# A change to a kernel

A Trainium2 kernel in raw Bass. Each change is traced through the code before it is run; then its result is given, and at the end why.

## The inputs

From the reference program:

~~~python
D_MODEL = 1024
BATCH = 1
SEQ = 512
DEPTH = 1
DEC_BATCH = 8
DEC_SEQ = 4
PAST_LEN = 1024
PAGE_SIZE = 128
HEAD_DIM = 64
NSA_WIDTH = 3 * D_MODEL // 4
NSA_HEADS = NSA_WIDTH // HEAD_DIM
NSA_GROUPS = 2
NSA_HPG = NSA_HEADS // NSA_GROUPS
CMP_LEN = 32
CMP_STRIDE = 16
CMP_HID = 64
SLC_BLOCK = 64
N_SELECT = 16
WINDOW = 512
Q_BLOCK = 64
FORCE_SCORE = 1e4
RWKV_WIDTH = 3 * D_MODEL // 4
RWKV_HEAD_DIM = 64
RWKV_HEADS = RWKV_WIDTH // RWKV_HEAD_DIM
DECAY_LORA = 64
ICL_LORA = 64
GATE_LORA = 128
RWKV_SPLITS = (RWKV_WIDTH, RWKV_WIDTH, RWKV_WIDTH, DECAY_LORA, ICL_LORA, GATE_LORA)
RWKV_PROJ = 3 * RWKV_WIDTH + DECAY_LORA + ICL_LORA + GATE_LORA
GN_EPS = 64e-5
MEM_TOKENS = 256
MEM_HEADS = 4
MEM_WIDTH = D_MODEL // 2
MEM_HEAD_DIM = MEM_WIDTH // MEM_HEADS
N_BRANCHES = 3
D_FF = ((-(-8 * D_MODEL // 3) + 255) // 256) * 256
NSA_KV_COLS = 3 * 2 * NSA_GROUPS * HEAD_DIM
RMS_EPS = 1e-6
kernel_name = 'nsa_rwkv7_memory_hybrid_step'
~~~

The reference program's inputs, by name, type and shape:

~~~text
x_prompt: float32 [1, 512, 1024]
x_sample: float32 [8, 4, 1024]
cache_cmp_k: float32 [1, 80, 128, 2, 64]
cache_cmp_v: float32 [1, 80, 128, 2, 64]
cache_slc_k: float32 [1, 80, 128, 2, 64]
cache_slc_v: float32 [1, 80, 128, 2, 64]
cache_win_k: float32 [1, 8, 512, 2, 64]
cache_win_v: float32 [1, 8, 512, 2, 64]
state_rwkv_shift: float32 [1, 8, 2560]
state_rwkv_wkv: float32 [1, 8, 12, 64, 64]
cache_mem_k: float32 [1, 8, 256, 4, 128]
cache_mem_v: float32 [1, 8, 256, 4, 128]
page_table: int32 [8, 8]
mem_prompt: float32 [1, 256, 1024]
attn_norm: float32 [1, 1024]
w_in: float32 [1, 1024, 7716]
cmp_pe_k: float32 [1, 32, 64]
cmp_w1_k: float32 [1, 2048, 64]
cmp_b1_k: float32 [1, 64]
cmp_w2_k: float32 [1, 64, 64]
cmp_pe_v: float32 [1, 32, 64]
cmp_w1_v: float32 [1, 2048, 64]
cmp_b1_v: float32 [1, 64]
cmp_w2_v: float32 [1, 64, 64]
rwkv_mu: float32 [1, 2560]
rwkv_w0: float32 [1, 768]
rwkv_w2: float32 [1, 64, 768]
rwkv_a0: float32 [1, 768]
rwkv_a2: float32 [1, 64, 768]
rwkv_g2: float32 [1, 128, 768]
rwkv_kk: float32 [1, 768]
rwkv_ka: float32 [1, 768]
rwkv_rk: float32 [1, 12, 64]
rwkv_ln_g: float32 [1, 768]
rwkv_ln_b: float32 [1, 768]
mem_norm: float32 [1, 1024]
w_mem_kv: float32 [1, 1024, 1024]
w_o_nsa: float32 [1, 768, 1024]
w_o_rwkv: float32 [1, 768, 1024]
w_o_mem: float32 [1, 512, 1024]
w_out: float32 [1, 1024, 1024]
ffn_norm: float32 [1, 1024]
w_gate: float32 [1, 1024, 2816]
w_up: float32 [1, 1024, 2816]
w_down: float32 [1, 2816, 1024]
final_norm: float32 [1024]
~~~

## The kernel

This version passes the check below. Parts that the changes do not touch are left out, as marked.

~~~python
import numpy as np
from contextlib import ExitStack
import concourse.bass as bass
from concourse import mybir
F32 = mybir.dt.float32
I32 = mybir.dt.int32
BF16 = mybir.dt.bfloat16
ALU = mybir.AluOpType
ACT = mybir.ActivationFunctionType
AX = mybir.AxisListType.X
P = 128
D = 1024
# ... lines 13 to 20 left out
MEM_H, MEM_T = 4, 256
PAST, PAGE = 1024, 128
NPG = PAST // PAGE
N_PHYS = NB * NPG * 5 // 4
WIN = 512
# ... lines 26 to 37 left out
T_Q, T_KV, T_MQ, N_IN = 0, 6, 12, 16
# ... lines 39 to 54 left out
def _segments():
    at = 0
    for name, n in (("ident", P), ("causal", P), ("cmpmask", QT * NC_P), ("cmp01", QT * NC_P),
# ... lines 58 to 61 left out
        SEG[name] = (at, at + n)
        at += n
    return at
N_CONST = _segments()
def constants():
    c = np.zeros((P, N_CONST), np.float32)
    def put(name, a):
# ... lines 69 to 71 left out
        assert a.shape[1] == hi - lo, (name, a.shape)
# ... lines 73 to 117 left out
def layout(i):
    f = lambda n: np.asarray(i[n])
    w = f("w_in")[0]
    at = np.cumsum([0, 768, 768, 36, 2560, 512, 3072])
    wq, wkv, wgn, wr, wmq, wmg = (w[:, a:b] for a, b in zip(at[:-1], at[1:]))
# ... lines 123 to 151 left out
    return {
# ... lines 153 to 159 left out
        "page_table": f("page_table").reshape(1, NB * NPG),
        "win_kT": f("cache_win_k")[0].reshape(NB, WIN, P).transpose(0, 2, 1),
        "win_v": f("cache_win_v")[0].reshape(NB, WIN, P),
        "mem_kT": f("cache_mem_k")[0].transpose(0, 3, 2, 1),
        "mem_v": f("cache_mem_v")[0].reshape(NB, MEM_T, MEM_H * P),
# ... lines 165 to 190 left out
def results(r):
# ... lines 192 to 198 left out
    mkv = r["mem_kv"].reshape(1, 1, MEM_T, 2, MEM_H, P)
# ... lines 200 to 211 left out
        self.engine, self.sem, self.n = engine, sem, 0
    def __call__(self, instruction):
        instruction.then_inc(self.sem, 1)
        self.n += 1
        self.engine.wait_ge(self.sem, self.n)
def program(nc, A):
    with ExitStack() as ctx:
        def sb(name, shape, dt=F32):
            return ctx.enter_context(nc.sbuf_tensor("sb_" + name, shape, dt))
        def sem(name):
            return ctx.enter_context(nc.semaphore(name))
        acc = [ctx.enter_context(nc.psum_tensor(f"acc{n}", [P, 2, 512], F32)) for n in range(4)]
        cst = sb("cst", [P, N_CONST])
        vec = sb("vec", [P, N_VEC])
        wgn = sb("wgn", [P, KT, 36])
        ring = sb("ring", [P, RING, D])
        onsaT = sb("onsaT", [P, HPG, T])
        omemT = sb("omemT", [P, MEM_H, T])
        gates_tm = sb("gates_tm", [P, QT + 1, 36])
        gates_s = sb("gates_s", [P, TS])
        stat = sb("stat", [P, 24])
        page_ids = sb("page_ids", [1, NB * NPG], I32)
        work = sb("work", [P, KT * T + 35200])
        at = [0]
        def region(start, *shape):
            if start is None:
                start = at[0]
            n = int(np.prod(shape))
            at[0] = start + n
            assert at[0] <= 35200, at[0]
            ap = work[:, KT * T + start:KT * T + start + n]
            names = "abcd"[:len(shape)]
            if len(shape) == 1:
                return ap
            return ap.rearrange(f"p ({' '.join(names)}) -> p {' '.join(names)}",
                                **dict(zip(names[1:], shape[1:])))
        def const(name, rows=P):
            lo, hi = SEG[name]
            return cst[0:rows, lo:hi]
        def v(name, k, n=1):
            return vec[:, VEC[name] + k:VEC[name] + k + n]
        ident = const("ident")
        LO, HI = slice(0, HALF_T), slice(HALF_T, T)
        hT = region(-KT * T, KT, T)
        qT = region(0, 6, T)
        kvT = region(None, 6, T)
        mqT = region(None, 4, T)
        in_all = region(0, N_IN, T)
        att0 = at[0]
        v_tm = region(None, 2, QT + 1, P)
        smp0 = at[0]
        mkT = region(None, MEM_H, MEM_T)
        mem_tm = region(None, 2, D)
        PROB_AT = at[0]
        bf_ident = region(PROB_AT + 2 * T, P // 2).bitcast(BF16)
# ... lines 267 to 274 stand in the diff
        b1 = region(None, 1)
        w2 = region(None, HD)
        att1 = at[0]
        hid = region(att1, NG, TS)
        kcT = region(None, TS)
        vc = region(None, P)
        c_shift = region(None, NG, HPG, NC_P)
        c_prob = region(None, HPG, NG, 32)
        c_probT = region(None, HPG // 2, P)
        moved_at = at[0]
        assert at[0] <= att1 + 3390
        om = omemT[:].rearrange("p h t -> p (h t)")
# ... lines 287 to 292 stand in the diff
        k_apart = region(-KT * T, 2, 4096)[:, :, 0:3 * NPG * P].rearrange("p b (n k c) -> p b n k c", k=3, c=P)
        k_pages = [region(smp1, 2, NPG, 3, P), k_apart]
        K_BUF, KEYS_IN = (0, 0, 1, 0), (2 * (NPG + 1) * 16, 4 * (NPG + 1) * 16, 2 * (NPG + 2) * 16, (5 * NPG + 4) * 16)
        spare = smp1 + 7168 + 2 * CMP // 2 * P
        k_win = [region(smp1 + 6144, 2, WIN)] * 2 + [region(spare + n * 2 * WIN, 2, WIN) for n in range(2)]
        v_slc = [ring[:, 0:4, :].rearrange("p b (n c) -> p b n c", c=P), region(smp0, 4, NPG, P)]
        v_win = [[ring[:, 4, b * WIN:(b + 1) * WIN].rearrange("p (n c) -> p n c", c=P) for b in range(2)]
                 + [region(3072 - KT * T + b * WIN, WIN // P, P) for b in range(2)],
                 [region(smp0 + 4096 + b * WIN, WIN // P, P) for b in range(4)]]
        hid_s = region(smp0 + 6144, NG, 2, NC_S)
        kc_s = region(None, 2, NC_S)
        assert at[0] <= smp1
        vc_s = region(T_CK * T, NB, P)
        assert at[0] <= T_SK * T
        sprobT = region(None, NG, 14, P)
        o_rows = region(None, 2, 6, HD)
        assert at[0] <= att0
        W0, WN0, C0 = 0, WIN, WIN + 2 * TS
        N0, S0, S_END = C0 + NC_S, C0 + NC_S + TS, C0 + NC_S + TS + PAST
        assert att1 + 3390 == att1 + NG * S_END
        scores = region(att1, 2, NG, S_END)
        score1 = att1 + NG * S_END
        A_CONV, A_SMALL, A_VC, A_KC = 0, P + 1, 2 * P, 2 * P
        IMP_AT, DVE_OUT = ((1, 0), (2, 1)), (0, 1, 2, 4, 5)
        segment = lambda name, n: cst[:, SEG[name][0]:SEG[name][0] + n]
        q_rows = cst[:, SEG["reset"][0] + 6 * TS:SEG["reset"][0] + 6 * TS + NB * 32].rearrange("p (b n) -> p b n", b=NB)
        new_k = segment("reset", 2 * TS).rearrange("p (k t) -> p k t", k=2)
        new_mq = cst[:, SEG["reset"][0] + 2 * TS:SEG["reset"][0] + 6 * TS].rearrange("p (h t) -> p h t", h=MEM_H)
        grep = segment("gram_p", 3 * HPG * TS).rearrange("p (n t) -> p n t", t=TS)
        imp = wgn[:].rearrange("p k c -> p (k c)")[:, 0:NG * 130].rearrange("p (g n) -> p g n", g=NG)
        o_gated = [o_rows[:, h].rearrange("p a b -> p (a b)")[:, 0:288].rearrange("p (s x) -> p s x", s=3) for h in range(2)]
        mem_at = [-KT * T + b * D for b in (0, 1, 2, 4, 5)] + [smp1 + b * D for b in (7, 8, 9, 10, 0, 1, 2, 3, 4, 5, 6)]
        mem_k = [[region(a, MEM_H, MEM_T) for a in mem_at[8 * h:8 * h + 4]] for h in range(2)]
        mem_v = [[region(a, 2, MEM_H * P) for a in mem_at[8 * h + 4:8 * h + 8]] for h in range(2)]
        mem_q = region(2048, 2, 4, MEM_H, 32)
        mem_p = region(score1 - 2048, 2, MEM_T)
        mem_pT = region(None, 2, 2, P)
        mem_o = region(None, 2, MEM_H * P)
        rwT = region(0, N_RW, T)
        rT, kT, vT = rwT[:, R_R:R_R + PAIRS], rwT[:, R_K:R_K + PAIRS], rwT[:, R_V:R_V + PAIRS]
        zT = region(None, PAIRS, T)
        R_BT = at[0]
        bT = region(None, PAIRS, T)
        bonusT = region(None, PAIRS, T)
        scan0 = at[0]
        kkT = region(scan0, PAIRS, T)
        tmp = region(None, 10, T)
        lw_w = region(None, 6 * P)
        shift9 = region(None, 20, NB)
        shift_now = region(None, 20, 1 + NB)
        mu1 = region(None, N_RW)
        ka1 = region(None, PAIRS)
        at_memT = at[0]
        gd_sig = region(32800, T)
        lw_g = region(None, 6 * P)
        assert at[0] == 34112
# ... lines 349 to 353 left out
        assert at[0] <= 32800
# ... lines 355 to 357 left out
        assert at[0] <= scan0 + PAIRS * T
# ... lines 359 to 364 left out
        assert at[0] <= scan0 + 16 * T
# ... lines 366 to 368 left out
        assert at[0] <= scan0 + PAIRS * T
# ... lines 370 to 373 left out
        assert at[0] <= smp1
        h_moved = [region(moved_at, 2, KT // 2, HALF_T), region(32800, KT // 2, HALF_T)]
        gn_slot = [const("reset"), region(32192, T)]
        assert moved_at + 2 * KT // 2 * HALF_T <= 32192 and at[0] <= 32800
# ... lines 378 to 393 left out
        S = region(None, PAIRS, C)
        w_s = region(None, PAIRS, C)
        assert at[0] <= 32800
        S_s = region(R_V * T, NB, PAIRS, C)
        S_out = region(scan0, PAIRS, NB, C)
        assert at[0] <= smp1 + 7168
# ... lines 400 to 403 left out
        at[0] += P
        assert at[0] <= att0
        yT = region(smp0, PAIRS, T)
        G = 3 * T
        assert at[0] + 2 * G <= smp1
        SIG_AT = (at[0], at[0] + G, score1, score1 + G, -KT * T, -KT * T + G, smp1, smp1 + G)
        SIG_GROUP = (0, 1, 2, 2, 3, 3, 4, 4)
        sig = [region(a, 3, T) for a in SIG_AT]
        assert SIG_AT[5] + G <= 4 * D - KT * T and SIG_AT[6] + G <= smp1 + 3 * D and SIG_AT[3] + G <= 35200
# ... lines 413 to 421 left out
        assert at[0] <= smp0 + KT * T
        m_sums = region(SIG_AT[0], 3, KT // 2, HALF_T)
        assert at[0] <= SIG_AT[1] + G
        n_sums = region(smp1 + 3264, 3, HPG // 2, HALF_T)
        kept_m = region(None, 2, 2, HALF_T)
        assert at[0] <= smp1 + 7 * D
# ... lines 428 to 458 left out
        spilled, sig_in = [sem("spilled0"), sem("spilled1")], [sem(f"sig_in{n}") for n in range(5)]
# ... lines 460 to 463 left out
        k_in, v_in, mk_in, mv_in = map(two, ("k_in", "v_in", "mk_in", "mv_in"))
# ... lines 465 to 467 left out
        sq_done, v_late = sem("sq_done"), sem("v_late")
# ... lines 469 to 471 left out
        ms_norm, ms_ft = sem("ms_norm"), sem("ms_ft")
        last_keys_in, LAST_KEYS = sig_in[SIG_GROUP[-1]], 16 * NPG
# ... lines 474 to 476 left out
        cs_mm, cs_shift, cs_exp, cs_prob, cs_turn, cs_copied, cs_out, cs_o = map(
            sem, ("cs_mm", "cs_shift", "cs_exp", "cs_prob", "cs_turn", "cs_copied", "cs_out", "cs_o"))
# ... lines 479 to 497 left out
        x_at = [*x_in[0:2], *mk_in, *mv_in, v_late, out_stored]
# ... lines 499 to 514 left out
        N_FILL = N_IN + 3 * KT
# ... lines 516 to 547 left out
        assert PLANNED[0] == STEPS7
# ... lines 549 to 572 left out
        def _(sp):
            def load(n, s, wait=None):
                if wait is not None:
                    sp.wait_ge(slot_used, wait)
                sp.dma_start(ring[:, s, :], A["w_stream"][n]).then_inc(w_in_slot[s], 16)
            def stream(first, last):
# ... lines 579 to 587 left out
                if rounds > 0:
                    with sp.Fori(n // RING, n // RING + rounds) as i:
                        for s in range(RING):
                            sp.wait_ge(slot_used, (i - 1) * RING + s + 1)
                            sp.dma_start(ring[:, s, :], A["w_stream"][bass.ds(i * RING + s, 1)]
# ... lines 593 to 597 left out
            for k in range(1, KT, 2):
                sp.dma_start(xT[:, k, :], A["x_T"][:, k, :]).then_inc(x_at[k], 16)
            for s in range(1, RING):
                load(s, s)
            stream(RING, S_IN + RING)
            def page(n):
                return sp.value_load(page_ids[0:1, n:n + 1], min_val=0, max_val=N_PHYS - 1)
            def pages_of(p, b):
                return [page((2 * p + b) * NPG + n) for n in range(NPG)]
            def page_keys(p, b, ids, first=0, last=NPG):
                for n in range(first, last):
                    sp.dma_start(k_pages[K_BUF[p]][:, b, n].rearrange("p k c -> p (k c)"),
                                 A["pages"][bass.ds(ids[n], 1), :, 0:3, :].rearrange("a p k c -> p (a k c)"))\
                      .then_inc(k_in[K_BUF[p]], 16)
            def window_keys(p):
                for b in range(2):
                    sp.dma_start(k_win[p][:, b, :], A["win_kT"][2 * p + b]).then_inc(k_in[K_BUF[p] if p < 3 else 1], 16)
            F_APART = 2 * (PAIRS - 1)
            for f in range(N_FILL):
                n = f - N_IN
                to = (qm_out[:, f] if f < T_KV else A["kvT"][f - T_KV] if f < T_MQ else
                      qm_out[:, f - 6] if f < N_IN else gates_out[n // 3, :, n % 3, :])
                if f < F_APART:
                    load(S_IN + f + RING, (S_IN + f) % RING, S_IN + f + 1)
                sp.wait_ge(fill_dve, f // 2 * 3 + (2 if f % 2 else 3))
                if f % 2:
                    sp.wait_ge(fill_act, f // 2 * 4 + 4)
                sp.dma_start(to, filled(f // 2)[:, f % 2, :]).then_inc(spilled[f % 2], 16)
                if f % 2 and f >= F_APART:
                    for x, groups in ((1, 1), (0, 4)):
                        if S_IN + f - x + RING < S_MERGE:
                            sp.wait_ge(fill_mm, 6 * (f // 2 + 1) + groups)
                            load(S_IN + f - x + RING, (S_IN + f - x) % RING, S_IN + f - x + 1)
                if f == N_FILL - 6:
                    sp.wait_ge(consts_in, 48)
                    sp.wait_ge(rows_mm, 1)
                    sp.wait_ge(wkv_stored, 32)
                    ids = pages_of(0, 0), pages_of(0, 1)
                    page_keys(0, 0, ids[0], 0, 5)
                elif f == N_FILL - 5:
                    page_keys(0, 0, ids[0], 5)
                    page_keys(0, 1, ids[1], 0, 2)
                elif f == N_FILL - 4:
                    page_keys(0, 1, ids[1], 2)
                elif f == N_FILL - 3:
                    window_keys(0)
            for n in range(2):
                sp.wait_ge(spilled[n], 16 * N_FILL // 2)
            def memory_keys(h, b):
                sp.dma_start(mem_k[h][b], A["mem_kT"][4 * h + b]).then_inc(mk_in[h], 16)
            def memory_values(h, b):
                sp.dma_start(mem_v[h][b], A["mem_v"][4 * h + b].rearrange("(k p) c -> p k c", p=P)).then_inc(mv_in[h], 16)
            page_keys(2, 0, pages_of(2, 0))
            window_keys(2)
            window_keys(3)
            ids = pages_of(1, 0), pages_of(1, 1)
            sp.wait_ge(ss_mm, 2)
            sp.wait_ge(sw_mm, 1)
# ... lines 656 to 667 stand in the diff
                      .then_inc(v_late, 16)
            late_values(0)
            sp.wait_ge(ss_mm, 4)
            page_keys(3, 0, ids_last[0])
            sp.wait_ge(ss_mm, 6)
            sp.wait_ge(sw_mm, 3)
            for b in range(4):
                memory_keys(0, b)
            memory_values(0, 0)
            sp.wait_ge(k_in[0], KEYS_IN[3])
            late_values(1)
            sp.wait_ge(su_mm, 4)
            for b in range(1, 4):
                memory_values(0, b)
            sp.wait_ge(sw_mm, 4)
            memory_keys(1, 0)
            sp.wait_ge(ss_mm, 8)
            for b in range(1, 4):
                memory_keys(1, b)
            for b in range(4):
                memory_values(1, b)
            sp.wait_ge(so_mm, 2)
            for n in range(S_MERGE, S_OUT):
                if n == S_MERGE + 2:
                    sp.wait_ge(st_mm, 8)
                width = MERGE_KS[MERGE_PLAN[(n - S_MERGE) % len(MERGE_PLAN)][0]] * P
                sp.wait_ge(slot_used, n - RING + 1)
                sp.dma_start(ring[:, n % RING, 0:width], A["w_stream"][n][:, 0:width]).then_inc(w_in_slot[n % RING], 16)
            stream(S_OUT, N_SLOTS)
            for b in range(2):
                for j in range(0, KT, 2):
                    sp.wait_ge(hf_done, KT + b * KT + j + 2)
                    cols = slice(b * HALF_T, (b + 1) * HALF_T)
                    sp.dma_start(A["yT"][:, j:j + 2, cols], x1T[:, j:j + 2, cols]).then_inc(out_stored, 16)
            sp.wait_ge(out_stored, 16 * (KT + 1))
        @block.gpsimd
        def _(pool):
            def fill_sums(u):
                slots = [S_IN + 2 * u + x for x in range(2)]
                a, b = (ring[:, n % RING, :].rearrange("p (k c) -> p k c", c=P) for n in slots)
                s1, s2, s4 = fill_s
                for n in slots:
                    pool.wait_ge(w_in_slot[n % RING], 16 * (n // RING + 1))
                if u:
                    pool.wait_ge(fill_mm, 6 * u - 4)
                pool.tensor_tensor(s1, b[:, 0::2], b[:, 1::2], ALU.add).then_inc(fill_w, 1)
                pool.wait_ge(fill_w, W_FILL + 4 * u + 1)
                pool.tensor_tensor(b[:, 0::2], a[:, 0::2], b[:, 0::2], ALU.subtract).then_inc(fill_w, 1)
                if u:
                    pool.wait_ge(fill_mm, 6 * u - 3)
                pool.tensor_tensor(s2, s1, a[:, 0::2], ALU.subtract).then_inc(fill_w, 1)
                pool.wait_ge(fill_w, W_FILL + 4 * u + 3)
                if u:
                    pool.wait_ge(fill_mm, 6 * u - 2)
# ... lines 722 to 738 left out
            store(pool.dma_start(A["win_v_out"][:, 0:WIN - NQ, :], A["win_v"][:, NQ:WIN, :]))
# ... lines 740 to 785 left out
            for n in range(2):
                pool.wait_ge(spilled[n], 16 * N_IN // 2)
            pool.dma_start(kvT[:, 0:2, 0:TP], A["kvT"][0:2, :, 0:TP].rearrange("n p t -> p n t")).then_inc(kv_in, 16)
            pool.dma_start(kvT[:, 0:2, TP:T], A["cmp_pe"]).then_inc(kv_in, 16)
            pool.dma_start(kvT[:, 2:6], A["kvT"][2:6].rearrange("n p t -> p n t")).then_inc(in_back, 16)
            pool.dma_start(qT, qm_out[:, 0:6]).then_inc(in_back, 16)
            pool.wait_ge(o_mm, NCH + 1)
            for g in range(2):
                pool.dma_start(w1[g * HD:(g + 1) * HD].rearrange("p a c h -> p a (c h)"), A["cmp_w1"]).then_inc(cmp_in, 16)
            pool.dma_start(b1, A["cmp_b1"]).then_inc(cmp_in, 16)
            pool.dma_start(w2, A["cmp_w2"]).then_inc(cmp_in, 16)
            pool.wait_ge(gates_stored, 16)
            for g in range(NG):
                pool.dma_start(grep[g * HD:(g + 1) * HD].rearrange("p n t -> p (n t)"),
                               bc(gate_rows[g * 18:(g + 1) * 18].rearrange("n t -> (n t)"), 0, HD)).then_inc(cmp_in, 16)
            for i in range(PAIRS):
                pool.wait_ge(wkv_sum, i + 1)
                pool.tensor_tensor(S_out[:, i], S_out[:, i], bc(pend[:, i, NCH:], 2, C), ALU.mult).then_inc(wkv_done, 1)
            pool.wait_ge(wkv_done, PAIRS)
            pool.dma_start(A["wkv_s"], S_out).then_inc(wkv_stored, 16)
            pool.dma_start(mqT, qm_out[:, 6:10]).then_inc(in_back, 16)
            fill_sums(LATE)
            pool.wait_ge(wkv_stored, 32)
            for i in range(PAIRS):
                pool.wait_ge(gn_done, i + 1)
                pool.dma_start(rwkv_out[:, i], zT[:, i, :]).then_inc(y_stored, 16)
                if i == PAIRS - 2:
                    fill_sums(MOVED)
            pool.wait_ge(cp_mm, 1)
            pool.dma_start(w1_two.rearrange("p a c h -> p a (c h)"), A["cmp_w1_two"]).then_inc(cmp_in, 16)
            pool.wait_ge(y_stored, 16 * (PAIRS + 1))
            pool.wait_ge(in_back, 48)
            pool.dma_start(mem_tm, A["mem_kv"].rearrange("(n p) d -> p n d", p=P)).then_inc(in_back, 16)
            fill_sums(MOVED + 1)
            pool.wait_ge(rows_done, 3)
            own(pool.memset(q_rows, 0.0))
            pool.tensor_copy(q_rows[:, :, 0:HPG * NQ].rearrange("p b (r q) -> p b r q", q=NQ),
                             qT[:, :, TP:T].rearrange("p r (b q) -> p b r q", q=NQ))
            pool.tensor_copy(new_k, in_all[:, T_SK:T_WK + 1:T_WK - T_SK, TP:T])
            pool.tensor_copy(new_mq, mqT[:, :, TP:T]).then_inc(sq_done, 1)
            fill_sums(MOVED + 2)
            pool.wait_ge(sq_done, 1)
            pool.dma_start(A["win_kT_out"][:, :, WIN - NQ:WIN].rearrange("b p q -> p b q"),
                           new_k[:, 1, :].rearrange("p (b q) -> p b q", q=NQ)).then_inc(wkv_stored, 16)
            for b in range(NB):
                pool.dma_start(A["win_v_out"][b, WIN - NQ:WIN, :], v_tm[b * NQ:(b + 1) * NQ, 1, QT, :])\
                    .then_inc(wkv_stored, 16)
            pool.wait_ge(wkv_stored, 16 * (NB + 3))
            def page(b, n):
                return pool.value_load(page_ids[0:1, b * NPG + n:b * NPG + n + 1], min_val=0, max_val=N_PHYS - 1)
            def last_keys(ids):
                for n in range(NPG):
                    pool.dma_start(k_pages[K_BUF[3]][:, 1, n].rearrange("p k c -> p (k c)"),
                                   A["pages"][bass.ds(ids[n], 1), :, 0:3, :].rearrange("a p k c -> p (a k c)"))\
# ... lines 840 to 847 stand in the diff
                                       A["pages"][bass.ds(at_, 1), :, 3, :].rearrange("a p c -> p (a c)"))\
                            .then_inc(v_in[h], 16)
            pool.wait_ge(consts_in, 48)
            pool.wait_ge(slot_used, S_MERGE)
# ... lines 852 to 857 stand in the diff
            pool.wait_ge(last_keys_in, LAST_KEYS)
            values(1, 1, 2, ids[2])
            pool.wait_ge(ss_mm, 6)
            own(pool.memset(mem_q, 0.0))
            for h in range(2):
                for n in range(MEM_H):
# ... lines 864 to 871 stand in the diff
            gates(0)
            pool.dma_start(yT, rwkv_out).then_inc(y_stored, 16)
            pool.wait_ge(ms_s, MS + 2)
            for m in range(1, 7):
                gates(m)
            pool.wait_ge(ms_pv, MS + 2)
            gates(7)
            pool.wait_ge(mg_part, 8)
            pool.dma_start(x1T, A["x_T"]).then_inc(in_back, 16)
        @block.tensor
        def _(pe):
            def weights(slot, it=None, each=0):
                s, count = slot % RING, 16 * (slot // RING + 1)
                assert each % RING == 0
                pe.wait_ge(w_in_slot[s], count if it is None else it * (16 * each // RING) + count)
                return ring[:, s, :].rearrange("p (k c) -> p k c", k=KT)
            def settle():
                pe.sem_inc(pe_passed, 1)
            def keep_clock(n):
                for _ in range(n):
                    pe.matmul(acc[0][:, 0, 0:P], ones_h, ones_h, start=True, stop=True)
            pe.wait_ge(means, 1)
            keep_clock(20)
            def run(out, w, x):
                n = len(x)
                for q in range(n):
                    mm = pe.matmul(out, w[:, q, :], x[q], start=q == 0, stop=q == n - 1)
                return mm
            def rw_unit(u):
                even, odd = slice(0, KT, 2), slice(1, KT, 2)
                s1, s2, s4 = (w_sums0[:, u % 2, s] for s in range(3))
                w = weights(S_RW + 2 * u)
                if u == 1:
                    pe.wait_ge(hT_ready, 1)
                else:
                    pe.wait_ge(rw_out, 5 * u - 7)
                for q in range(KT // 2):
                    mm = pe.matmul(bank(u, 0), w[:, 2 * q, :], hT[:, 2 * q, LO], start=q == 0, stop=q == KT // 2 - 1)
                    if u == 1 and q == 0:
                        mm.then_inc(slot_used, 1)
                mm.then_inc(rw_mm, 1)
                if u == 1:
                    pe.wait_ge(hT_ready, 2)
                    pe.wait_ge(rw_out, 1)
                else:
                    pe.wait_ge(rw_out, 5 * u - 5)
                run(bank(u, 1), w[:, odd], [hT[:, 2 * q + 1, LO] for q in range(KT // 2)]).then_inc(rw_mm, 1)
                pe.wait_ge(rw_w, 2 * u)
                if u == 1:
                    pe.wait_ge(hT_ready, 3)
                run(bank(u, 2), s4, [hT[:, 2 * q + 1, HI] for q in range(KT // 2)]).then_inc(rw_mm, 1)
                w = weights(S_RW + 2 * u + 1)
                if u == 1:
                    pe.wait_ge(rw_x, X_SUMS + 1)
# ... lines 926 to 1222 left out
            for c in range(NCH + 1):
# ... lines 1224 to 1235 left out
                for l in range(1, levels):
                    after, t1, _ = chunk(c + 1)
# ... lines 1238 to 1370 left out
            for t in range(QT):
# ... lines 1372 to 1390 left out
                if t == QT - 1:
                    pe.wait_ge(in_back, 64)
                    pe.wait_ge(cs_shift, QT)
                    for h in range(MEM_H):
# ... lines 1395 to 1529 left out
            def att_values(u):
# ... lines 1531 to 1535 left out
                for n, (b, k) in enumerate((b, k) for b in bs for k in range(t + 1)):
                    for g in range(NG):
                        mm = pe.matmul(acc[3][g * HD:(g + 1) * HD, r % 2, t * P:(t + 1) * P],
                                       v_tm[:, b, k, g * HD:(g + 1) * HD], probsT[:, u % 2, g, n * P:(n + 1) * P],
# ... lines 1540 to 1542 left out
            def memory_scores(t):
# ... lines 1544 to 1548 left out
                for h in range(MEM_H):
# ... lines 1550 to 1559 left out
                if u == 3:
                    pe.wait_ge(sw_done, 1)
                if N_ATT <= u < N_ATT + 2:
                    memory_scores(u - N_ATT)
                    att_turn(u - 2)
                if u >= 3:
                    att_values(u - 3)
            memory_scores(2)
            for t in range(QT):
                pe.wait_ge(ma_prob, MA + t + 1)
                if t >= 1:
                    pe.wait_ge(ma_copied, MA + 2 * t)
                for x in range(2):
                    for h in (2 * x, 2 * x + 1):
                        for n in range(2):
                            mm = pe.transpose(acc[2][:, x, (h % 2 * 2 + n) * P:(h % 2 * 2 + n + 1) * P],
                                              m_probs[t % 2][:, h, n * P:(n + 1) * P], ident)
                    mm.then_inc(ma_turn, 1)
                if t == 0:
                    memory_scores(3)
                if t >= 2:
                    pe.wait_ge(ma_done, MA + t - 1)
                else:
                    pe.wait_ge(at_o, HPG - 1 + t)
                for x in range(2):
                    pe.wait_ge(ma_copied, MA + 2 * t + x + 1)
                    for h in (2 * x, 2 * x + 1):
                        for n in range(2):
                            mm = pe.matmul(acc[3][:, t % 2, h * P:(h + 1) * P], mem_tm[:, n, TP + h * P:TP + (h + 1) * P],
                                           m_probT[t % 2][:, h * 2 + n, :], start=n == 0, stop=n == 1)
                mm.then_inc(ma_pv, 1)
            for p in range(1, 4):
                sample_pair(p)
            def turn_window(h, g, to):
                for k in range(5):
                    mm = pe.transpose(acc[to][:, k // 4, k % 4 * P:(k % 4 + 1) * P], scores[:, h, g, k * P:(k + 1) * P], ident)
                mm.then_inc(st_mm, 1)
            def turn_pages(h, g, to):
                for k in range(NPG):
                    mm = pe.transpose(acc[to][:, k // 4, k % 4 * P:(k % 4 + 1) * P],
                                      scores[:, h, g, S0 + k * P:S0 + (k + 1) * P], ident)
                mm.then_inc(st_mm, 1)
            def turn_new(h, to):
                for g in range(NG):
                    mm = pe.transpose(acc[to][0:TS, 0, g * P:(g + 1) * P], scores[:, h, g, N0:S0], ident)
                mm.then_inc(st_mm, 1)
            def branch(h, s_, parts, last=True):
                for k, (r, slot, value) in enumerate(parts):
                    for g in range(NG):
                        for b in range(4):
                            rows = slice(b * 32, (b + 1) * 32)
                            mm = pe.matmul(acc[2][rows, h, (s_ * NG + g) * HD:(s_ * NG + g + 1) * HD], sprobT[r, g, slot, rows],
                                           value(b)[r, g * HD:(g + 1) * HD], start=s_ == 0 and g == 0, stop=last and k == len(parts) - 1,
                                           skip_group_check=True)
# ... lines 1614 to 1622 stand in the diff
            def window_rest(h):
                branch(h, 2, [(every_row, k, lambda b, k=k: v_win[h][b][:, k, :]) for k in range(2, 4)]
                       + [(new_rows, 4, lambda b: v_tm[:, 1, QT, :])]).then_inc(so_mm, 1)
            def page_part(h, first, last):
                return branch(h, 1, [(every_row, 6 + k, lambda b, k=k: v_slc[h][:, b, k, :]) for k in range(first, last)], False)
            def page_values(h):
                settle()
                page_part(h, 0, NPG)
                branch(h, 1, [(new_rows, 5, lambda b: v_tm[:, 0, QT, :])]).then_inc(so_mm, 1)
            def turn_out(h):
                pe.wait_ge(so_done, h + 1)
                for s_ in range(3):
                    mm = pe.transpose(acc[h][:, 0, s_ * P:(s_ + 1) * P],
                                      o_rows[:, h, 2 * s_:2 * s_ + 2, :].rearrange("p g d -> p (g d)"), ident)
                mm.then_inc(sf_mm, 1)
            def memory_rows(h):
                pe.wait_ge(sq_done, h + 2)
                pe.wait_ge(mk_in[h], 80)
                for n in range(MEM_H):
                    for b in range(4):
                        rows = slice(b * 32, (b + 1) * 32)
                        mm = pe.matmul(acc[3][rows, 1 - h, 0:MEM_T], mem_q[:, h, b, n, :], mem_k[h][b][:, n, :],
                                       start=n == 0, stop=n == MEM_H - 1, skip_group_check=True)
                mm.then_inc(ms_s, 1)
            def memory_turn(h):
                pe.wait_ge(ms_exp, MS + h + 1)
                for n in range(2):
                    mm = pe.transpose(acc[3][:, 1 - h, MEM_T + n * P:MEM_T + (n + 1) * P], mem_p[:, h, n * P:(n + 1) * P], ident)
                mm.then_inc(ms_turn, 1)
            def memory_values(h):
                pe.wait_ge(ms_copied, MS_TURNS + h + 1)
                pe.wait_ge(mv_in[h], 80)
                pe.wait_ge(so_done, h + 1)
                settle()
                for n in range(2):
                    for b in range(4):
                        rows = slice(b * 32, (b + 1) * 32)
                        mm = pe.matmul(acc[2][rows, h, :], mem_pT[:, h, n, rows], mem_v[h][b][:, n, :],
                                       start=n == 0, stop=n == 1, skip_group_check=True)
                mm.then_inc(ms_pv, 1)
            def memory_out(h):
                pe.wait_ge(ms_norm, MS_NORM + h + 1)
                pe.wait_ge(ms_copied, MS_TURNS + 2)
                for n in range(MEM_H):
                    mm = pe.transpose(acc[3][:, h, n * P:(n + 1) * P], mem_o[:, h, n * P:(n + 1) * P], ident)
                mm.then_inc(ms_ft, 1)
            pe.wait_ge(sx_exp, 3)
            pe.wait_ge(ss_act, 4)
            turn_window(0, 0, 0)
            pe.wait_ge(sw_done, 4)
            turn_window(0, 1, 3)
            pe.wait_ge(ss_dve, DVE_OUT[4])
            turn_pages(0, 0, 1)
            pe.wait_ge(st_act, 1)
            turn_pages(0, 1, 0)
# ... lines 1678 to 1704 left out
            page_part(1, 0, NPG // 2)
            memory_values(0)
            page_part(1, NPG // 2, NPG)
# ... lines 1708 to 1842 left out
        def _(act):
# ... lines 1844 to 1896 left out
            def evict_seven(u, ph):
                bank_, scale = acc[3][:, (7 * u + ph) % 2, 0:HALF_T], fill_scale(2 * u)
                if ph == 6:
                    act.wait_ge(slot_used, S_IN + 2 * u + 2)
                    if u:
                        act.wait_ge(spilled[1], 16 * u)
                    to = filled(u)[:, 1, LO]
                else:
                    act.wait_ge(fill_mm, 6 * u + ph + 1)
                    if ph == 2:
                        if u:
                            act.wait_ge(spilled[0], 16 * u)
# ... lines 1909 to 2086 left out
                    act.wait_ge(ss_mm, 2 * p + 1)
                    act.activation(scores[r, h, :, S0:S0 + PAST // 2], acc[0][r], ACT.Copy).then_inc(ss_act, 1)
                if p == 0:
                    act.preload_act_table_set("natural_log_exp_and_others")
                    first_pages()
                act.wait_ge(sk_mm, p + 1)
                act.activation(kc_s, acc[2][:, 1, A_KC:A_KC + 2 * NC_S].rearrange("p (b n) -> p b n", b=2), ACT.Copy)\
                   .then_inc(sk_done, 1)
                act.activation(vc_s[HD:HD + NC_S, 2 * p:2 * p + 2, :].rearrange("p b c -> p (b c)"),
                               acc[2][HD:HD + NC_S, 0, A_VC:A_VC + 2 * P], ACT.Copy).then_inc(sk_done, 1)
                if p:
                    first_pages()
                    window_evict(p)
            def window_evict(p):
                h, r = p // 2, slice(p % 2 * HD, p % 2 * HD + HD)
                act.wait_ge(sw_mm, p + 1)
                act.activation(scores[r, h, :, W0:WN0], acc[3][r], ACT.Copy).then_inc(sw_done, 1)
            act.wait_ge(cs_out, QT)
            act.activation(small[:, 95:96], stat[:, 21:22], ACT.Gelu_apprx_tanh)
            pair_evict(0)
            def att_exp(u):
                r, t, bs = ATT_UNITS[u]
                w, nb, c = (t + 1) * P, len(bs), 16 * (u % 2)
                act.wait_ge(at_max, u + 1)
                if u >= 3:
                    act.wait_ge(at_turn, u - 2)
                for g in range(NG):
                    for n in range(nb):
                        at_, keys = c + g * nb + n, slice(n * w, (n + 1) * w)
                        ins = act.activation(probs[u % 3][:, g, keys], acc[u % 2][:, g, keys], ACT.Exp,
                                             bias=small[:, at_:at_ + 1], accum_out=small[:, at_ + 4:at_ + 5])
                ins.then_inc(at_exp, 1)
            def att_copy(u):
                r, t, bs = ATT_UNITS[u]
                n = len(bs) * (t + 1) * P
                act.wait_ge(at_turn, u + 1)
                if u >= 2:
                    act.wait_ge(at_pv, u - 1)
                act.activation(probsT[:, u % 2, :, 0:n], acc[2][:, :, 0:n], ACT.Copy).then_inc(at_copied, 1)
            def memory_exp(t):
                act.wait_ge(ma_max, MA + t + 1)
                if t >= 2:
                    act.wait_ge(ma_turn, MA + 2 * (t - 1))
                d = 32 + 12 * (t % 2)
                for h in range(MEM_H):
                    ins = act.activation(m_probs[t % 2][:, h, :],
                                         acc[t % 2][:, h // 2, h % 2 * MEM_T:(h % 2 + 1) * MEM_T], ACT.Exp,
                                         bias=small[:, d + h:d + h + 1], accum_out=small[:, d + 4 + h:d + 5 + h])
                ins.then_inc(ma_exp, 1)
            att_exp(0)
            window_evict(0)
            for u in range(1, N_ATT + 2):
                if u >= 2:
                    att_copy(u - 2)
# ... lines 2141 to 2148 stand in the diff
                    act.wait_ge(ma_pv, MA + t - 1)
                for x in range(2):
                    act.wait_ge(ma_turn, MA + 2 * t + x + 1)
                    act.activation(m_probT[t % 2][:, 4 * x:4 * x + 4].rearrange("p a c -> p (a c)"), acc[2][:, x, :], ACT.Copy)\
                       .then_inc(ma_copied, 1)
            def memory_out(t):
                act.wait_ge(ma_pv, MA + t + 1)
                act.activation(omemT[:, :, t * P:(t + 1) * P], acc[3][:, t % 2, :].rearrange("p (h t) -> p h t", h=MEM_H),
                               ACT.Copy).then_inc(ma_done, 1)
            memory_exp(1)
            memory_copy(0)
            memory_exp(2)
            memory_out(0)
            memory_copy(1)
            memory_exp(3)
            memory_copy(2)
            memory_out(1)
            memory_copy(3)
            memory_out(2)
            memory_out(3)
            def branch_exp(h, x, c0, c1):
                act.wait_ge(sx_max, 3 * h + x + 1)
                for g in range(NG):
                    at_ = 16 * h + 2 * x + g
                    ins = act.activation(scores[:, h, g, c0:c1], scores[:, h, g, c0:c1], ACT.Exp,
                                         bias=small[:, at_:at_ + 1], accum_out=small[:, at_ + 8:at_ + 9])
                ins.then_inc(sx_exp, 1)
            def window_turned(n, g, frm):
                act.wait_ge(st_mm, n)
                act.activation(sprobT[:, g, 0:5, :].rearrange("p a c -> p (a c)"),
                               acc[frm][:].rearrange("p a c -> p (a c)")[:, 0:5 * P], ACT.Copy).then_inc(st_act, 1)
            def pages_turned(n, g, frm):
                act.wait_ge(st_mm, n)
                act.activation(sprobT[:, g, 6:14, :].rearrange("p a c -> p (a c)"), acc[frm][:].rearrange("p a c -> p (a c)"),
                               ACT.Copy).then_inc(st_act, 1)
            def new_turned(n, frm):
                act.wait_ge(st_mm, n)
                act.activation(sprobT[0:TS, :, 5, :], acc[frm][0:TS, 0, 0:2 * P].rearrange("p (g c) -> p g c", g=NG), ACT.Copy)\
                   .then_inc(st_act, 1)
            pair_evict(1)
            branch_exp(0, 0, C0, C0 + NC_S)
            branch_exp(0, 1, W0, WN0 + TS)
            pair_evict(2)
            branch_exp(0, 2, N0, S_END)
            pair_evict(3)
            window_turned(1, 0, 0)
            branch_exp(1, 0, C0, C0 + NC_S)
            window_turned(2, 1, 3)
            branch_exp(1, 1, W0, WN0 + TS)
            pages_turned(3, 0, 1)
            pages_turned(4, 1, 0)
            new_turned(5, 3)
            act.wait_ge(so_mm, 1)
            window_turned(6, 0, 0)
# ... lines 2203 to 2289 left out
        def _(dve):
# ... lines 2291 to 2408 left out
            def join_seven(u, ph):
# ... lines 2410 to 2414 left out
                if u and ph > 3:
                    dve.wait_ge(spilled[tile], 16 * u)
# ... lines 2417 to 2531 left out
            for c in range(NCH + 1):
# ... lines 2533 to 2542 left out
                for l in range(1, levels):
                    after, kind1, _ = chunk(c + 1)
# ... lines 2545 to 2623 left out
            for n in range(2):
                dve.wait_ge(spilled[n], 16 * LATE)
# ... lines 2626 to 2821 left out
            for h in range(2):
                dve.wait_ge(ms_ft, MS_FT + h + 1)
                for n in range(MEM_H):
# ... lines 2825 to 3055 left out
~~~

## The check

Each version is built for the chip and then run in the instruction-level simulator with its race detector on. The run must end, and the outputs must be finite and agree with the reference within bounds. A version can fail by a data race, a semaphore race, a deadlock, NaN or inf, wrong values, a read of memory that it has not written, or a refusal by the build. The simulator fills memory that was never written with NaN and refuses most reads of bytes that still belong to an earlier tile.

## Change 1, to the kernel above

~~~diff
--- before.py
+++ after.py
@@ -267,8 +267,6 @@
         bf_causal = region(None, P // 2).bitcast(BF16)
         bf_cmp = region(None, QT * NC_P // 2).bitcast(BF16)
         late_at = at[0]
-        m_probT = [region(None, MEM_H * 2, P) for _ in range(2)]
-        assert at[0] <= 16800
         smp1 = 16800
         w1_two = region(smp1 + 7168, 2, CMP // 2, P)
         w1 = region(smp1 + 7168, 2, CMP, P)
@@ -287,6 +285,7 @@
         assert 2 * 2 * TP <= MEM_H * T
         probs = [om[:, n * 2 * TP:(n + 1) * 2 * TP].rearrange("p (g k) -> p g k", g=2) for n in range(2)] + [region(PROB_AT, 2, TP)]
         probsT = region(att1 + 3390, 2, 2, TP)
+        m_probT = [probsT[:, n].rearrange("p g (a c) -> p (g a) c", c=P) for n in range(2)]
         m_probs = [region(None, MEM_H, MEM_T), region(PROB_AT, MEM_H, MEM_T)]
         small = sb("small", [P, 96])
         pre_bias = small[:, 94:95]
@@ -656,12 +655,14 @@
             page_keys(1, 0, ids[0])
             page_keys(1, 1, ids[1])
             window_keys(1)
+            sp.dma_start(v_win[1][1], A["win_v"][5].rearrange("(k p) c -> p k c", p=P)).then_inc(v_late, 16)
+            for b in range(2):
+                sp.dma_start(v_win[1][2 + b], A["win_v"][6 + b].rearrange("(k p) c -> p k c", p=P)).then_inc(v_late, 16)
             ids, ids_last = pages_of(2, 1), (pages_of(3, 0), pages_of(3, 1))
             sp.wait_ge(sq_done, 1)
             sp.wait_ge(ma_done, MA + QT)
             page_keys(2, 1, ids)
             def late_values(b):
-                sp.dma_start(v_win[1][2 + b], A["win_v"][6 + b].rearrange("(k p) c -> p k c", p=P)).then_inc(v_late, 16)
                 for n in range(NPG):
                     sp.dma_start(v_slc[1][:, 2 + b, n, :],
                                  A["pages"][bass.ds(ids_last[b][n], 1), :, 3, :].rearrange("a p c -> p (a c)"))\
@@ -840,8 +841,9 @@
                         .then_inc(last_keys_in, 16)
             def values(h, first, last, ids=None):
                 for b in range(first, last):
-                    pool.dma_start(v_win[h][b], A["win_v"][4 * h + b].rearrange("(k p) c -> p k c", p=P))\
-                        .then_inc(v_in[h], 16)
+                    if (h, b) != (1, 1):
+                        pool.dma_start(v_win[h][b], A["win_v"][4 * h + b].rearrange("(k p) c -> p k c", p=P))\
+                            .then_inc(v_in[h], 16)
                     for n in range(NPG):
                         at_ = ids[n] if ids else page(4 * h + b, n)
                         pool.dma_start(v_slc[h][:, b, n, :],
@@ -852,6 +854,8 @@
             values(0, 0, 4)
             ids = [[page(b, n) for n in range(NPG)] for b in (4, NB - 1, 5)]
             pool.wait_ge(ma_done, MA + QT)
+            for n in range(2):
+                pool.wait_ge(spilled[n], 16 * N_FILL // 2)
             values(1, 0, 1, ids[0])
             pool.wait_ge(ss_mm, 4)
             last_keys(ids[1])
@@ -864,8 +868,6 @@
                     ins = pool.tensor_copy(mem_q[:, h, :, n, n * NQ:(n + 1) * NQ],
                                            new_mq[:, n, h * 16:(h + 1) * 16].rearrange("p (b q) -> p b q", q=NQ))
                 ins.then_inc(sq_done, 1)
-            for n in range(2):
-                pool.wait_ge(spilled[n], 16 * N_FILL // 2)
             def gates(m):
                 pool.dma_start(sig[m], gates_out[m]).then_inc(sig_in[SIG_GROUP[m]], 16)
             pool.wait_ge(so_mm, 4)
@@ -1614,9 +1616,9 @@
                 return mm
             every_row, new_rows, chunk_part = slice(0, P), slice(0, TS), slice(HD, HD + NC_S)
             def window_values(h):
-                pe.wait_ge(v_in[h], (2 if h else 4) * (NPG + 1) * 16)
+                pe.wait_ge(v_in[h], (2 * NPG + 1 if h else 4 * (NPG + 1)) * 16)
                 if h:
-                    pe.wait_ge(v_late, 2 * (NPG + 1) * 16 + 16)
+                    pe.wait_ge(v_late, (2 * NPG + 3) * 16 + 16)
                 settle()
                 branch(h, 0, [(chunk_part, 4, lambda b: vc_s[:, 4 * h + b, :])])
                 branch(h, 2, [(every_row, k, lambda b, k=k: v_win[h][b][:, k, :]) for k in range(2)], False)
@@ -2141,8 +2143,6 @@
                 if u < N_ATT:
                     att_exp(u)
                 if u == N_ATT:
-                    for n in range(2):
-                        act.wait_ge(spilled[n], 16 * N_FILL // 2)
                     memory_exp(0)
             def memory_copy(t):
                 if t >= 2:
~~~

### Trace

1. Hunks in the diff's order.
 - Layout: `m_probT` loses its own 2048 columns at `late_at`, and the assert goes with it.
 - Layout: `m_probT[n]` becomes a view of `probsT[:, n]`.
 - sp: `v_win[1][1]`, `[2]` and `[3]` load right after `window_keys(1)`, all counting on `v_late`. `late_values` keeps only its page loads.
 - pool: `values` skips the window load for (1, 1).
 - pool: the two full `spilled` waits move up, from before `gates` to before `values(1, 0, 1, ...)`.
 - pe: `window_values` gets new counts on `v_in[1]` and `v_late`.
 - act: two full `spilled` waits before `memory_exp(0)` go.

2. Addresses, relative to the end of hT, with T = 544, TP = 512, QT = 4. `att0` = 16T = 8704. `v_tm` takes 2·5·128 = 1280, so `smp0` = 9984. `mkT` ends at 11008 and `mem_tm` at 13056 = `PROB_AT`. `bf_ident` is 14144 to 14208 and `bf_causal` ends at 14272. With 31 chunk columns `bf_cmp` ends at 14334 = `late_at`. The old `m_probT` was then 14334 to 16382, which fits the removed assert. `smp1` = 16800 is a literal, and the next region has an explicit start, so nothing after it shifts.

3. View shape: `probsT` is [P, 2, 2, 512] F32. `probsT[:, n]` is [P, 2, 512], and `p g (a c) -> p (g a) c` with c = 128 gives [P, 8, 128]. Strides are 512 for g and 128 for a, so the merge is one step of 128. The ACT output slice `4x:4x+4` is 512 contiguous columns, and PE reads `h * 2 + n` from 0 to 7. Dtype and partitions are those of the old buffer. `m_probs[0]` is still `region(None, ...)` after `probsT`, because the new line makes no `region` call. Shape and position close.

4. Can `memory_copy(0)` overwrite `probsT` while PE still reads attention probabilities? ACT waits `ma_turn` at MA + 1. That increment rides on transposes that PE issues after the attention loop and `memory_scores(2)`; the loop carries `att_values(u - 3)`. The PSUM page of the Trainium skill states that MATMULs start and complete in program order, so every earlier `att_values` read is finished. The earlier ACT write, `att_copy`, was itself awaited by PE through `at_copied`; the exact `att_values` wait is left out, but it must cover the same read in the old code.

5. Trips of the memory loop. t = 0: ACT writes buffer 0 and PE waits `ma_copied` at MA + 1 and MA + 2 before reading it. t = 2: ACT waits `ma_pv` at MA + 1 before rewriting buffer 0, which is after PV of t = 0. t = 3: it waits MA + 2 before rewriting buffer 1. Two disjoint halves are kept, so the rotation closes.

6. The life of `probsT` is now longer; who overwrites it next? S_END = 3390 / 2 = 1695, so `scores[:, 1]` starts at att1 + 3390, exactly on `probsT`. It also covers `m_probs[0]`. On ACT, `pair_evict(2)` follows `memory_out(3)`, which waits `ma_pv` at MA + 4. DVE's evictions of the second half are left out. Their source is PE output from `sample_pair(2)`, issued after the last `ma_pv` matmul, so PE's completion order covers them if they wait on that output. An early memset of that half is not visible, and it would also have had to spare `m_probs[0]`. `mem_p` to `mem_o` end at `score1`, below `probsT`. `gates(2)` and `gates(3)` land on `score1` only after `ms_s` reaches MS + 2. No printed line conflicts.

7. `h_moved[1]` at 32800 to 33888 and `gn_slot[1]` at 32192 also touch `probsT`. Taking CMP = 16, att1 = 16800 + 7168 + 4096 + 65 = 28129, so `probsT` is 31519 to 33567. The attention loop's `att_copy` calls already write the range before `memory_copy(0)` does, on the same engine, so the new write is the later one. `m_probs[0]`, 33567 to 34591, shares 33567 to 33888 with `h_moved[1]`. Could the removed ACT wait have protected PE's fill reads there? ACT evicts fill banks through `fill_mm`, and in phase 6 through `slot_used`, in its own queue. How those units interleave with attention is left out, but `memory_exp(0)` waits for `ma_max`, which derives from PE's `memory_scores(0)` at u = N_ATT. No printed line puts a fill matmul later.

8. What was the removed ACT wait for? `spilled` says that the DMAs have read the filled tile. The old `m_probT` began at `late_at`, the address kept for late storage. `m_probs[1]` shares `PROB_AT` with `probs[2]`, which `att_exp(2)` already wrote before the removed wait. Where late `filled(u)` lives is not printed, though the name and DVE's wait for 16·LATE fit `late_at`. With `m_probT` gone from there, ACT no longer writes it in this phase.

9. Other users of that transitive order: pool's `ma_done` wait used to imply the spill. `v_win[1][0]` is 14080 to 14592 and would touch a tile at 14334. The added pool waits stand before `values(1, 0, 1, ...)`, and still before `gates`, so DRAM reads of `gates_out` remain ordered too. sp waits for both full spills before `page_keys(2, 0)`. Both sides close.

10. Early window loads: `v_win[1][1]` is 14592 to 15104, `[2]` ends at 15616, `[3]` at 16128. They now run during attention, without `ma_done`. The old `m_probT` is no longer there, `bf_cmp` ends at 14334, `hid_s` starts at 16128, and `v_slc[1]` ends at 14080. A late tile of 2T = 1088 would be 14334 to 15422, whose readers sp has awaited. Fill scratch, if placed here, was consumed before the last fill could be joined and spilled. Attention scratch in this range is not printed; one still live until `memory_copy(0)` would be exposed, but none appears. Only `v_win[1][0]` overlaps the bf constants, and it keeps the `ma_done` wait.

11. Contents and counts. Index 5 is 4 + 1, and 6 + b is 4 + (2 + b). `v_in[1]`: trip b = 0 gives 1 + 8 DMAs, trip b = 1 gives 8; 17·16 = 272 = `(2 * NPG + 1) * 16`. `v_in[0]` stays 36·16. `v_late`: one x load, three windows, 16 pages: 20·16 = 320 = `(2 * NPG + 3) * 16 + 16`. PE waits for the full totals, so the DMA page's warning about partial counts meeting a wait is respected. The x load's own wait for 16 belongs to the start of the kernel, long before `ss_mm` reaches 2, so new increments cannot stand in for it.

12. Deadlock: the sp additions wait for nothing new. Pool's moved wait needs sp's fill loop, which needs `fill_sums`, printed earlier on pool. ACT only lost waits. Nothing closes a cycle.

13. The riskiest new access is the early load of `v_win[1][1..3]`, closed on printed lines by sp's `spilled` loop and by `m_probT` moving away. The second is `m_probT` inside `probsT`, closed by `act.wait_ge(ma_turn, ...)` and, at its end, by `ma_pv` before `pair_evict(2)`. The remaining doubt lies in omitted scratch placement. The forecast is a pass.

Verdict before the run: it passes the check (chance of passing: 82 in 100).

### Result

The version passed the check. It also gave the right result on a Trainium2 chip.

## Why change 1 passed

A near version failed with a data race:

~~~text
RaceCondition: Single-core race (core 0)
WRITE(sb_work) without proper synchronization with prior op READ(sb_work) that updates spilled0 to 320, but this WRITE only waited on spilled0 >= 304. Both are SDMA packets (numbered per (queue, engine) ring, over the whole run, in the order their producers registered them): prior is packets on HWDGE queue of SP (qSPDynamicHW) engines 0,1,2,3,4,5,6,7,8,9,10,11,12,13,14,15 (#128 on engine 0); current is packets on SWDGE queue 0 (qPoolDynamic) engines 0,1,2,3,4,5,6,7,8,9,10,11,12,13,14,15 (#79 on engine 0): different DMA queues, and nothing but a waited semaphore orders packets across queues. Re [cut]
[cut]
~~~

From that version to this one:

~~~diff
--- before.py
+++ after.py
@@ -656,5 +656,5 @@
             page_keys(1, 1, ids[1])
             window_keys(1)
-            sp.dma_start(v_win[1][1], A["win_v"][5].rearrange("(k p) c -> p k c", p=P)).then_inc(v_in[1], 16)
+            sp.dma_start(v_win[1][1], A["win_v"][5].rearrange("(k p) c -> p k c", p=P)).then_inc(v_late, 16)
             for b in range(2):
                 sp.dma_start(v_win[1][2 + b], A["win_v"][6 + b].rearrange("(k p) c -> p k c", p=P)).then_inc(v_late, 16)
@@ -855,4 +855,6 @@
             ids = [[page(b, n) for n in range(NPG)] for b in (4, NB - 1, 5)]
             pool.wait_ge(ma_done, MA + QT)
+            for n in range(2):
+                pool.wait_ge(spilled[n], 16 * N_FILL // 2)
             values(1, 0, 1, ids[0])
             pool.wait_ge(ss_mm, 4)
@@ -867,6 +869,4 @@
                                            new_mq[:, n, h * 16:(h + 1) * 16].rearrange("p (b q) -> p b q", q=NQ))
                 ins.then_inc(sq_done, 1)
-            for n in range(2):
-                pool.wait_ge(spilled[n], 16 * N_FILL // 2)
             def gates(m):
                 pool.dma_start(sig[m], gates_out[m]).then_inc(sig_in[SIG_GROUP[m]], 16)
@@ -1617,7 +1617,7 @@
             every_row, new_rows, chunk_part = slice(0, P), slice(0, TS), slice(HD, HD + NC_S)
             def window_values(h):
-                pe.wait_ge(v_in[h], (2 if h else 4) * (NPG + 1) * 16)
+                pe.wait_ge(v_in[h], (2 * NPG + 1 if h else 4 * (NPG + 1)) * 16)
                 if h:
-                    pe.wait_ge(v_late, 2 * (NPG + 1) * 16 + 16)
+                    pe.wait_ge(v_late, (2 * NPG + 3) * 16 + 16)
                 settle()
                 branch(h, 0, [(chunk_part, 4, lambda b: vc_s[:, 4 * h + b, :])])
~~~

The easiest place to break was pool's first load for the second half, `values(1, 0, 1, ids[0])`, against sp's last spill out of `filled(...)`. In the kernel before the change, ACT waited `spilled[n]` for `16 * N_FILL // 2` = 320 before `memory_exp(0)`. Pool's `ma_done` wait for `MA + QT` came after ACT's `memory_out(3)`, so it carried that order to pool.

The change removes the ACT wait. Pool now waits for both `spilled` semaphores itself, directly before `values(1, 0, 1, ids[0])`.

The near version also lacked the ACT wait, and had pool's own wait only before `gates`. Its message fits: a read on SP's queue brings `spilled0` to 320, while a SWDGE write had waited only for 304. 304 = 16·19 matches `act.wait_ge(spilled[0], 16 * u)` in the last fill unit, u = 19, which is likely where that lower count came from.

The destination is likely `v_win[1][0]`, at 14080 to 14592 past hT, across `late_at` = 14334. The message names neither tile, and the address of `filled` is not printed. The deciding rule is in the message, and the Trainium skill's DMA page agrees: only a waited completion semaphore orders DMAs across queues.

The trace in hindsight. The forecast was right. Step 9 decided it: it saw that pool's `ma_done` wait "used to imply the spill" and closed the gap with the added pool waits, which is the near version's race. Step 13 ranked the early sp loads as riskiest, where the near run broke on pool's write. Steps 4, 6, 7, 8 and 10 rested partly on left-out lines: the `att_values` wait, DVE's evictions, the fill interleaving, the place of `filled` and the attention scratch. Step 7 also took CMP = 16 and step 2 took 31 chunk columns. The pass settles the left-out orders for the simulator. The recounted sums hold: 17·16 = 272, 20·16 = 320, and `probsT` at 31519 to 33567.

To carry over. When a wait is removed from one engine because its own buffer moved, list the other engines and DMA queues that got their order through it by a later semaphore. Check that each knows the full count, by its own wait or through a later semaphore that still carries it, before its first write to the shared bytes.
